# A change to a kernel

A Trainium2 kernel in raw Bass. Each change is traced through the code before it is run; then its result is given, and at the end why.

## The inputs

From the reference program:

~~~python
D_MODEL = 1024
BATCH = 1
SEQ = 512
DEPTH = 1
DEC_BATCH = 8
DEC_SEQ = 1
PAST_LEN = 4096
PAGE_SIZE = 128
PLE_DIM = 256
A_WIDTH = D_MODEL
A_GROUPS = 8
A_GROUP_DIM = A_WIDTH // A_GROUPS
A_CHUNK = 128
GLA_HEADS = 4
GLA_DK = D_MODEL // 2 // GLA_HEADS
GLA_DV = D_MODEL // GLA_HEADS
GLA_RANK = 16
GLA_TAU = 16.0
GLA_CHUNK = 16
PEER_HEADS = 8
PEER_NKEYS = 128
PEER_N = PEER_NKEYS * PEER_NKEYS
PEER_DKEY = 256
PEER_TOPK = 16
PEER_BLOCK = 128
DEEPNORM_ALPHA = (2.0 * DEPTH) ** 0.25
DEEPNORM_BETA = (8.0 * DEPTH) ** -0.25
LN_EPS = 1e-5
IN_SIZES = (A_WIDTH, A_WIDTH, GLA_HEADS * GLA_DK, GLA_HEADS * GLA_DK, GLA_HEADS * GLA_DV, GLA_HEADS * GLA_DV, GLA_RANK, D_MODEL, D_MODEL)
IN_COLS = sum(IN_SIZES)
kernel_name = 'hybrid_gmlp_gla_peer_decoder_step'
_drawn_inputs = setup_inputs
def setup_inputs(seed: int = 0) -> dict:
    key = jax.random.key(seed)
    ks = jax.random.split(key, 32)
    def nrm(k, shape, scale):
        return jax.random.normal(k, shape, jnp.float32) * scale
    return {
        'x_prompt': nrm(ks[0], (BATCH, SEQ, D_MODEL), 1.0),
        'x_sample': nrm(ks[1], (DEC_BATCH, DEC_SEQ, D_MODEL), 1.0),
        'state_gla': nrm(ks[2], (DEPTH, DEC_BATCH, GLA_HEADS, GLA_DK, GLA_DV), 0.5),
        'p_prompt': nrm(ks[3], (DEPTH, BATCH, SEQ, PLE_DIM), 1.0),
        'p_sample': nrm(ks[4], (DEPTH, DEC_BATCH, DEC_SEQ, PLE_DIM), 1.0),
        'w_in': nrm(ks[5], (DEPTH, D_MODEL, IN_COLS), D_MODEL ** -0.5),
        'w_s': nrm(ks[6], (DEPTH, A_GROUPS, A_CHUNK, A_CHUNK), A_CHUNK ** -0.5),
        'b_s': 1.0 + nrm(ks[7], (DEPTH, A_GROUPS, A_CHUNK), 0.1),
        'ln_v_g': 1.0 + nrm(ks[8], (DEPTH, A_WIDTH), 0.05),
        'ln_v_b': nrm(ks[9], (DEPTH, A_WIDTH), 0.02),
        'w_gk': nrm(ks[10], (DEPTH, GLA_RANK, GLA_HEADS * GLA_DK), GLA_RANK ** -0.5),
        'b_gk': nrm(ks[11], (DEPTH, GLA_HEADS * GLA_DK), 0.1),
        'gla_norm_g': 1.0 + nrm(ks[12], (DEPTH, GLA_DV), 0.05),
        'w_br_a': nrm(ks[13], (DEPTH, A_WIDTH, D_MODEL), A_WIDTH ** -0.5),
        'w_br_b': nrm(ks[14], (DEPTH, GLA_HEADS * GLA_DV, D_MODEL), (GLA_HEADS * GLA_DV) ** -0.5),
        'w_o': nrm(ks[15], (DEPTH, D_MODEL, D_MODEL), DEEPNORM_BETA * D_MODEL ** -0.5),
        'ln1_g': 1.0 + nrm(ks[16], (DEPTH, D_MODEL), 0.05),
        'ln1_b': nrm(ks[17], (DEPTH, D_MODEL), 0.02),
        'peer_wq': nrm(ks[18], (DEPTH, D_MODEL, PEER_HEADS * PEER_DKEY), D_MODEL ** -0.5),
        'peer_keys': nrm(ks[19], (DEPTH, PEER_HEADS, 2, PEER_NKEYS, PEER_DKEY // 2), (PEER_DKEY // 2) ** -0.5),
        'peer_u': nrm(ks[20], (DEPTH, PEER_N, D_MODEL), D_MODEL ** -0.5),
        'peer_v': nrm(ks[21], (DEPTH, PEER_N, D_MODEL), DEEPNORM_BETA),
        'ln2_g': 1.0 + nrm(ks[22], (DEPTH, D_MODEL), 0.05),
        'ln2_b': nrm(ks[23], (DEPTH, D_MODEL), 0.02),
        'w_pe': nrm(ks[24], (DEPTH, PLE_DIM, D_MODEL), PLE_DIM ** -0.5),
        'w_pg': nrm(ks[25], (DEPTH, D_MODEL, D_MODEL), D_MODEL ** -0.5),
    }
def setup_inputs(seed=0):
    import zlib
    import numpy as np
    out = dict(_drawn_inputs(seed))
    spreads = {}
    factors = {'ln_v_b': 2.857, 'ln2_b': 3.224}
    for name, (base, spread) in spreads.items():
        noise = np.random.default_rng([zlib.crc32(name.encode()), seed]).standard_normal(out[name].shape)
        drawn = base * np.exp(spread * noise) if base else spread * noise
        out[name] = __import__('jax').numpy.asarray(drawn.astype(out[name].dtype))
    for name, factor in factors.items():
        out[name] = (out[name] * factor).astype(out[name].dtype)
    return out
~~~

## The kernel

This version passes the check below. Parts that the changes do not touch are left out, as marked.

~~~python
import math
from contextlib import ExitStack
import concourse.bass as bass
from concourse import mybir
F32 = mybir.dt.float32
U32 = mybir.dt.uint32
ALU = mybir.AluOpType
ACT = mybir.ActivationFunctionType
AX = mybir.AxisListType
D = 1024
T, S = 512, 8
N = T + S
NT = T // 128
KC = D // 128
G = 8
H, DK, DV, RANK = 4, 128, 256, 16
PH, NK, TOPK = 8, 128, 16
SLOTS = PH * TOPK
EPS = 1e-5
ALPHA = 2.0 ** 0.25
TAU = 16.0
NEG = -3.0e38
BC = 256
BLOCKS = [f"{name}{i}" for name, width in (("q", H * DK), ("k", H * DK), ("v", D), ("va", D), ("ua", D), ("r", D),
                                           ("ga", D), ("gb", D), ("bra", D), ("brb", D)) for i in range(width // BC)]
TILES = ((0, 1), (2, 3, NT))
NG = (256, 256 + S)
CW = 256 + S
RING = 3
ROUTE_PARTS = 7
AHEAD = 4
UB, VB = 6, 8
PAIR = 2 * TOPK
ITERS = NT * PH
SAMPLE_ROUTES_AT = 21
SAMPLE_DOTS_AT, SAMPLE_SUMS_AT = 26, 28
REST_AT = {0: 18, 1: 20, 2: 27, NT: 30}
def group(j):
    return 0 if j < 2 else 1
def rows(j):
    return 128 if j < NT else S
def cols(j):
    return slice(128 * j, 128 * j + rows(j))
def local(j):
    return slice(128 * (j % 2), 128 * (j % 2) + 128) if j < NT else slice(256, CW)
def columns(g, name):
    return [("job", g, name, i, c) for i in range(2 if name in ("q", "k") else 4) for c in range(2)]
def natural(g, name, i):
    return [("job", g, name, i, j) for j in TILES[g]]
def weave(a, b):
    out, done = [], 0
    for i, e in enumerate(a):
        out.append(e)
        upto = (i + 1) * len(b) // len(a)
        out += b[done:upto]
        done = upto
    return out
def mixers(g):
    j0, j1 = TILES[g][:2]
    q = columns(g, "q")
    out = [("job", g, "low", 0)] + q[:2] + [("job", g, "decay", h) for h in range(H)] + [("soft", g)] + q[2:]
    out += [("scan", g)] + columns(g, "k")
    v = [natural(g, "v", i) for i in range(4)]
    out += v[0] + [("decays", j0)] + v[1] + [("decays", j1)] + v[2] + ([("decays", NT)] if g else []) + v[3]
    r = columns(g, "r")
    att, o, kv, ot = ({j: [("job", g, name, i, j) for i in range(2)] for j in TILES[g]} for name in ("att", "o", "kv", "ot"))
# ... lines 67 to 82 left out
    ua = columns(g, "ua")
    vln = [("vln", j, part) for j in TILES[g] for part in range(2)]
    out += weave(ua, vln)
    out += weave(columns(g, "ga"), [("job", g, "z", half, j) for j in TILES[g] for half in range(2)])
    out += columns(g, "bra")
    return out
def out_rows(g):
    return [("job", g, "wo", i, j) for i in range(4) for j in TILES[g]]
def queries(g):
    return [("job", g, "wq", i, j) for i in range(PH) for j in TILES[g]]
def cost(e):
    if e[0] == "job":
        return {"low": 1.5, "decay": 1.0, "wo": 3.8, "wq": 3.8, "att": 1.2, "o": 1.6, "kv": 1.0, "ot": 1.0, "z": 2.0,
                "outer": 1.4, "os": 3.2, "sk": 1.0, "t1": 1.0, "t2": 1.0}.get(e[2], 3.6)
    return 1.0
def spread_over(events, first, last):
    table, total, run = {}, sum(cost(e) for e in events), 0.0
    start = first[0] * TOPK + first[1]
    n = last[0] * TOPK + last[1] - start + 1
    for e in events:
        at = start + min(int(run / total * n), n - 1)
        table.setdefault(divmod(at, TOPK), []).append(e)
        run += cost(e)
    return table
def turn(g, name, j):
    return [("job", g, name, half, j) for half in range(2)]
def rest(j):
    return turn(1, "t2", j) + [("job", 1, w, s, j) for s in range(4) for w in ("pg", "pe")]
def choice(j, h):
    parts = [("route", j, h, part) for part in range(ROUTE_PARTS)]
    return parts[:2] + [("q turn", j, h), ("scores", j, h)] + parts[2:]
def choices_at():
    table = {}
    def put(events, step, slots):
        for e, k in zip(events, slots):
            table.setdefault(divmod(TOPK * step + k, TOPK), []).append(e)
    for r in range(1, ITERS):
        if r == 1:
            put(choice(0, 1), -1, (1, 2, 2, 3, 4, 5, 6, 7, 8))
        elif r - 3 in range(SAMPLE_ROUTES_AT - 1, SAMPLE_ROUTES_AT + 2):
            put(choice(*divmod(r, PH)), r - 3, (8, 9, 10, 11, 12, 13, 14, 15, 15))
        elif r == 2 * PH:
            put(choice(*divmod(r, PH)), r - 3, (7, 9, 10, 11, 13, 15, 16, 18, 20))
        else:
            put(choice(*divmod(r, PH)), r - 3, (5, 7, 8, 10, 12, 14, 16, 18, 20))
    for half in range(2):
        put(choice(NT, half), SAMPLE_ROUTES_AT + half, (0, 1, 2, 3, 4, 5, 6, 7, 7))
    put([("samples",)], SAMPLE_ROUTES_AT + 1, (7,))
    return table
def plan():
    x1 = [[("x1", j, part) for part in range(2)] for j in range(NT + 1)]
    wo, wq = out_rows(0), queries(0)
    out = mixers(0) + wo[:7] + x1[0][:1] + wo[7:] + x1[0][1:] + turn(0, "t1", 0) + wq[:1]
    out += choice(0, 0)
    out += x1[1] + turn(0, "t1", 1) + wq[1:2]
    second = out_rows(1) + [e for j in TILES[1] for e in x1[j]]
    second += [e for j in TILES[1] for e in turn(1, "t1", j)]
    wq2 = queries(1)
    behind = spread_over(wq[2:] + mixers(1) + second + wq2[:1], (-1, 0), (13, 6))
    behind.update(spread_over(wq2[1:], (13, 10), (15, 15)))
    for j, at in REST_AT.items():
        for k, e in enumerate(rest(j)):
            behind.setdefault((at, k + 2), []).append(e)
    choices = choices_at()
    for n in range(-1, ITERS + 1):
        for k in range(TOPK):
            if n == SAMPLE_DOTS_AT and k % 2 == 0:
                out.append(("sample dot", k // 2))
            if n == SAMPLE_SUMS_AT and k == 0:
                out.append(("sample weights",))
            if n == SAMPLE_SUMS_AT and k in (3, 11):
                out += [("job", 1, "ssum", s, k // 8) for s in range(2)]
            if n == SAMPLE_SUMS_AT and k in (13, 15):
                out.append(("x2", NT, k // 2 - 6))
            if n + 1 < ITERS:
                out.append(("dots", n + 1, k))
            if n > PH and n % PH == 1 and k in (1, 3):
                out.append(("x2", n // PH - 1, k // 2))
            if n in range(ITERS) and k == 1:
                out.append(("weights", n))
                if n % 2:
                    out.append(("spread", n // 2))
            if n >= 1 and k % 4 == 3:
                out.append(("sums", n - 1, k - 3))
            b = (TOPK * (n - SAMPLE_DOTS_AT) + k + 1) // 2
            if k % 2 and b in range(S):
                out += [("job", 1, "row", b, s) for s in range(2)]
            out += choices.get((n, k), [])
            out += behind.get((n, k), [])
        if n + 1 < ITERS:
            out.append(("gelu", n + 1))
    out += [("x2", NT - 1, part) for part in range(2)] + rest(NT - 1)
    return out
PLAN = plan()
JOB = {e: n for n, e in enumerate(e for e in PLAN if e[0] == "job")}
ON_DVE = ("kv", "ot", "outer", "brb", "z", "bra", "wo", "pe", "row", "ssum")
ACT_DONE = {e: n + 1 for n, e in enumerate(e for e in JOB if e[2] not in ON_DVE)}
DVE_DONE = {e: n + 1 for n, e in enumerate(e for e in JOB if e[2] in ON_DVE)}
JOB_AT = list(JOB)
BANKS = 3
FIRST = 32 - S
def stream_of(g):
    order = [(name, 2 if name in ("q", "k") else 4) for name in ("q", "k", "v", "r", "gb", "brb", "va", "ua", "ga", "bra")]
    out = [(g, name, i) for name, n in order for i in ((2, 3, 0, 1) if name == "gb" else range(n))]
    out += [(g, "wo", i, half) for i in range(2) for half in range(2)]
    return out + [(g, "wq", i, half) for i in range(PH // 2) for half in range(2)]
STREAM = stream_of(0) + stream_of(1)
AT = {b: s for s, b in enumerate(STREAM)}
def last_job(b):
    return max(n for e, n in JOB.items() if e[1:3] == b[:2] and e[3] // (2 if b[1] in ("wo", "wq") else 1) == b[2])
def numbers(keys):
    return {k: n for n, k in enumerate(keys)}
ROUTE = numbers(e[1:3] for e in PLAN if e[0] == "route" and e[3] == 0)
LN = numbers(e[:2] for e in PLAN if e[0] in ("vln", "x1", "x2") and e[2] == 0)
X2 = numbers(e[1] for e in PLAN if e[0] == "x2" and e[2] == 0)
REST = numbers(e[4] for e in PLAN if e[0] == "job" and e[2:4] == ("pe", 3))
PT_IN = {j: sum(16 if i == NT else 128 for i in list(REST)[:REST[j] + 1]) for j in REST}
U_SAMPLE, V_SAMPLE = (SAMPLE_DOTS_AT + 1) * TOPK, (SAMPLE_SUMS_AT - 1) * TOPK
def u_number(n, k):
    before = k // 2 + 1 if n == SAMPLE_DOTS_AT + 1 else S if n > SAMPLE_DOTS_AT else 0
    return n * TOPK + k + before
def u_sample(b):
    return U_SAMPLE + 3 * b
def v_number(n, k):
    before = 4 * (1 + k // 8) if n == SAMPLE_SUMS_AT - 1 else S if n >= SAMPLE_SUMS_AT else 0
    return n * TOPK + k + before
def v_sample(b):
    return V_SAMPLE + b % 4 + 12 * (b // 4)
def tokens_of(k):
    return 8 * (k % 4) + k // 4
def decoder_step(nc, x_all, x_t, state, p_t, w_blk, w_gkl, w_gk, b_gk, ws_t, ws0, b_s, lnv_g, lnv_b, gn_g,
                 w_o, ln1_g, ln1_b, w_q, keys_t, u_tab, v_tab, ln2_g, ln2_b, w_pe, w_pg,
                 y_all, st_p, st_s, cv_p, cv_s):
    with ExitStack() as ctx:
        def sem(name):
            return ctx.enter_context(nc.semaphore(name))
        def tensor(name, shape, dt=F32):
            return ctx.enter_context(nc.sbuf_tensor(name, shape, dt))
        WORDS = 51944
# ... lines 222 to 224 left out
        placed = []
        def at(off, *shape, dtype=F32):
            n = math.prod(shape)
            assert off + n <= WORDS, (off, n)
            placed.append(off)
            t = nc.alloc_sbuf_tensor_at(f"at{off}_{len(placed)}", [128, *shape], dtype, offset=base + 4 * off)
            return t[(slice(None),) * (1 + len(shape))]
        place = [0]
        def room(n):
            place[0] += n
            return place[0] - n
        def take(*shape):
            return at(room(math.prod(shape)), *shape)
        TW = KC * CW
        O_RING = room(RING * 2048)
        ring = [at(O_RING + 2048 * i, KC, BC) for i in range(RING)]
        ring_wide = [at(O_RING + 2048 * i, KC // 2, 512) for i in range(RING)]
        keysT = take(2 * PH, NK)
        O_X1 = room((NT + 1) * D)
        x1 = at(O_X1, NT + 1, D)
        O_LNA = room(2 * D)
        lna_g, lna_b = at(O_LNA, D), at(O_LNA + D, D)
        qS = at(O_LNA, 2, 256)
        ln2g, ln2b = take(D), take(D)
        wsT = take(G, 128)
        Sst = take(H, DV)
        gkl, wgk = take(CW)[0:RANK], take(H * DK)[0:RANK]
        gl = take(KC, RANK)
        bsrow = take(G * 128)[0:1]
        ubuf = [take(D) for _ in range(UB)]
        vbuf = [take(D) for _ in range(VB)]
        wpadV = [take(PAIR, 32) for _ in range(2)]
        Q = [take(PH, 256) for _ in range(2)]
        onehot = take(2, TOPK, TOPK)
        scores = onehot.rearrange("p a b c -> p (a b c)")[:, 0:2 * NK].rearrange("p (a b) -> p a b", a=2)
        cand = onehot.rearrange("p a b c -> p (a b c)")[:, 2 * NK:2 * NK + TOPK * TOPK]
        qT = take(2, 128)
        O_X, O_QK, O_R = room(TW), room(TW), room(TW)
        xT, qkT, rT = (at(o, KC, CW) for o in (O_X, O_QK, O_R))
        gbT, x1T, uaT = qkT, qkT, rT
        O_L = room(2592)
        logT, gaT = at(O_L, H, CW), at(O_L, KC, CW)
        Ep, Em = at(O_L + H * CW, H, 128), at(O_L + H * CW + 512, H, 128)
        o_at = O_L + H * CW
        oN = [at(o_at, H, DV), at(O_X1 + 2 * D, H, DV)]
        attS, knat = at(o_at + 1024, 2, 128), at(o_at + 1280, 2, 128)
        knatS = at(o_at + 1024, H, 128)[0:S]
        kpad = at(O_L, S, 128)[0:S]
        S0 = at(O_X1 + 2 * D, S, DV)
        mask, ones = take(128), take(128)
        aP = take(128)
        assert place[0] == WORDS, place[0]
        wpg = [at(O_RING, KC, 512), at(O_QK, KC, 512)]
        sg, pT = at(O_RING + 4096, D), at(O_RING + 5120, 2, 128)
        wpe = at(O_X, 2, D)
        x2T = at(O_L, KC, 128)
        idxS, gatesS = at(O_L + 1024, 2, TOPK, dtype=U32), at(O_L + 1056, 2, TOPK)
        idxT, gateT = at(O_L + 1088, PAIR, dtype=U32), at(O_L + 1120, PAIR)
        wpad = at(O_L + 1280, S, S)
        hS, aS = (at(O_L + 1344 + S * i, S) for i in range(2))
        hS2 = at(O_L + 1376, 2, S)
        def values(j):
            return x1[:, 2 + j % 2, :] if j < NT else x1[:, NT, :]
        def q_of(j, h):
            return Q[j % 2][:, h, :] if j < NT else qS[:, h, :]
# ... lines 290 to 292 left out
        wgt, wT = tensor("wgt", [128, 2, PAIR]), tensor("wT", [128, 2, PAIR])
        idxV = [tensor(f"idxV{i}", [128, PAIR], U32) for i in range(4)]
        vals, e12 = (tensor(n, [128, 2, TOPK]) for n in ("vals", "e12"))
        abf = vals
# ... lines 297 to 315 left out
        Y = ctx.enter_context(nc.psum_tensor("Y", [128, 2, 512], F32))
        PJ = ctx.enter_context(nc.psum_tensor("PJ", [128, BANKS, 512], F32))
        R = ctx.enter_context(nc.psum_tensor("R", [128, 512], F32))
        XD = ctx.enter_context(nc.psum_tensor("XD", [128, 1024], F32))
# ... lines 320 to 333 left out
        var_ok, sd_ok, vn_ok, m_ok, x1_ok, x2_ok = (sem(n) for n in ("var_ok", "sd_ok", "vn_ok", "m_ok", "x1_ok", "x2_ok"))
        varr_ok, sdr_ok, nmr_ok, qn_ok, qt_done, qt_ok, s_done, sc_ok, exp_in, exp_ok, route_ok, idxv_ok = (sem(n) for n in (
            "varr_ok", "sdr_ok", "nmr_ok", "qn_ok", "qt_done", "qt_ok", "s_done", "sc_ok", "exp_in", "exp_ok", "route_ok", "idxv_ok"))
        u_in = [sem(f"u_in{i}") for i in range(UB)]
        v_in = [sem(f"v_in{i}") for i in range(VB)]
# ... lines 339 to 344 left out
        def _(sp):
            def load_block(s):
                b = STREAM[s]
                if s >= RING:
                    sp.wait_ge(pj_done, last_job(STREAM[s - RING]) + 1)
                if b[1] == "wo":
                    sp.dma_start(ring_wide[s % RING], w_o[b[2]][:, 4 * b[3]:4 * b[3] + 4, :]).then_inc(blk_in[s % RING], 16)
                elif b[1] == "wq":
                    sp.dma_start(ring_wide[s % RING], w_q[b[2]][:, 4 * b[3]:4 * b[3] + 4, :]).then_inc(blk_in[s % RING], 16)
                else:
                    sp.dma_start(ring[s % RING], w_blk[BLOCKS.index(f"{b[1]}{b[2]}")]).then_inc(blk_in[s % RING], 16)
            def load_v_norm():
                sp.dma_start(lna_g, lnv_g.partition_broadcast(128)).then_inc(lnv_in, 16)
                sp.dma_start(lna_b, lnv_b.partition_broadcast(128)).then_inc(lnv_in, 16)
            def load_p(j):
                if j == NT:
                    sp.dma_start(pT[:, :, 0:S], p_t[:, :, cols(j)]).then_inc(pt_in, 16)
                    return
                for c in range(2):
                    natural_order = p_t[:, c, cols(j)].rearrange("p (j b i) -> p b j i", j=4, b=4)
                    for b in range(4):
                        sp.dma_start(pT[:, c, 32 * b:32 * b + 32].rearrange("p (j i) -> p j i", j=4),
                                     natural_order[:, b]).then_inc(pt_in, 16)
# ... lines 368 to 387 left out
            for s, b in enumerate(STREAM):
                both.setdefault(last_job(b), []).append(s)
            rest_order = list(REST)
            for e in PLAN:
                if e[0] == "job":
# ... lines 393 to 395 left out
                    if e == ("job", 0, "ga", 3, 1):
                        sp.wait_ge(pj_done, JOB[e] + 1)
                        sp.dma_start(xT, x_t[:, :, 256:N]).then_inc(x2_in, 16)
                    if e == ("job", 1, "wq", PH - 1, NT):
                        sp.wait_ge(pj_done, JOB[e] + 1)
                        for i in range(2):
# ... lines 402 to 423 left out
                    if e[2:4] == ("pe", 3):
# ... lines 425 to 432 left out
                        else:
                            natural_order = y_all[cols(j), :].rearrange("(j c i) d -> c j i d", j=4, c=4)
                            for c in range(4):
                                sp.dma_start(natural_order[c], x1[32 * c:32 * c + 32, j, :]).then_inc(y_out, 16)
                elif e[0] == "vln" and e[2] == 1:
                    j = e[1]
                    if j >= 3:
# ... lines 440 to 442 left out
                        sp.wait_ge(vn_ok, j + 1)
                        sp.dma_start(lna_g, ln1_g.partition_broadcast(128)).then_inc(ln1_in, 16)
                        sp.dma_start(lna_b, ln1_b.partition_broadcast(128)).then_inc(ln1_in, 16)
                elif e == ("x1", 1, 1):
                    sp.wait_ge(x1_ok, 2)
                    load_v_norm()
            sp.wait_ge(stp_out, 16)
            sp.wait_ge(cv_out, 32)
            sp.wait_ge(s0_out, 16 * H)
            sp.wait_ge(y_out, 16 * (4 * NT + 1))
        @block.gpsimd
        def _(pool):
            pool.memset(ident[:, :], 0.0).then_inc(pool_chain, 1)
            pool.memset(mask, 1.0).then_inc(pool_chain, 1)
            pool.memset(ones, 1.0).then_inc(const_ok, 1)
            pool.memset(qpad[:, :, :], 0.0).then_inc(const_ok, 1)
            pool.iota(iotau[:, :], pattern=[[1, TOPK]], base=0, channel_multiplier=0).then_inc(pool_chain, 1)
            pool.wait_ge(pool_chain, 3)
            pool.tensor_copy(iota16[:, :], iotau[:, :]).then_inc(const_ok, 1)
            pool.affine_select(out=ident[:, :], in_=ident[:, :], compare_op=ALU.not_equal, fill=1.0, base=0,
                               pattern=[[-1, 128]], channel_multiplier=1).then_inc(const_ok, 1)
            pool.affine_select(out=mask, in_=mask, compare_op=ALU.is_ge, fill=0.0, base=0,
                               pattern=[[1, 128]], channel_multiplier=-1).then_inc(const_ok, 1)
            def gather_u(m, rows_of):
                if m >= UB:
                    pool.wait_ge(u_used, m - UB + 1)
                pool.indirect_dma_start(ubuf[m % UB], None, u_tab, bass.IndirectOffsetOnAxis(rows_of, 0)).then_inc(
                    u_in[m % UB], 16)
            def gather_v(m, rows_of):
                if m >= VB:
                    pool.wait_ge(v_used, m - VB + 1)
                pool.indirect_dma_start(vbuf[m % VB], None, v_tab, bass.IndirectOffsetOnAxis(rows_of, 0)).then_inc(
                    v_in[m % VB], 16)
            for n in range(-1, ITERS + 1):
                if n + 1 < ITERS:
                    pool.wait_ge(route_ok, ROUTE[divmod(n + 1, PH)] + 1)
                if n == SAMPLE_DOTS_AT:
                    pool.wait_ge(ids_ok, 2)
                if n >= 1:
                    pool.wait_ge(idxv_ok, (n - 1) // 2 + 1)
                for k in range(TOPK):
                    if n == SAMPLE_DOTS_AT and k % 2 == 0:
                        gather_u(u_sample(k // 2), idxT[:, FIRST + k // 2:FIRST + k // 2 + 1])
                    if n == SAMPLE_SUMS_AT and k % 8 == 0:
                        for b in range(k // 2, k // 2 + 4):
                            gather_v(v_sample(b), idxT[:, FIRST + b:FIRST + b + 1])
                    if n + 1 < ITERS:
                        gather_u(u_number(n + 1, k), idx[:, (n + 1) % AHEAD, k:k + 1])
                    if n >= 1:
                        g = tokens_of((n - 1) % 2 * TOPK + k)
                        gather_v(v_number(n - 1, k), idxV[(n - 1) // 2 % 4][:, g:g + 1])
        @block.scalar
        def _(act):
            chain = [0]
            def link(ins):
                chain[0] += 1
                ins.then_inc(act_chain, 1)
                act.wait_ge(act_chain, chain[0])
            def evacuate(e):
                _, g, name, i, c = e if len(e) == 5 else (*e, None)
                ng = NG[g]
                src = PJ[:, JOB[e] % BANKS, :]
                act.wait_ge(pj_done, JOB[e] + 1)
                if name == "low":
                    act.activation(gkl[:, 0:ng], src[0:RANK, 0:ng], ACT.Copy).then_inc(pj_act, 1)
                elif name == "decay":
                    act.activation(logT[:, i, 0:ng], src[:, 0:ng], ACT.Identity, bias=bgk[:, i:i + 1]).then_inc(pj_act, 1)
                elif name in ("q", "k"):
                    act.activation(qkT[:, (0 if name == "q" else H) + 2 * i + c, 0:ng], src[:, 0:ng], ACT.Copy,
                                   scale=DK ** -0.5 if name == "q" else 1.0).then_inc(pj_act, 1)
                elif name == "r":
                    if (i, c) == (0, 0):
                        act.wait_ge(mid_ok, g + 1)
                    act.activation(rT[:, 2 * i + c, 0:ng], src[:, 0:ng], ACT.Silu).then_inc(pj_act, 1)
                elif name == "gb":
                    act.activation(gbT[:, 2 * i + c, 0:ng], src[:, 0:ng], ACT.Sigmoid).then_inc(pj_act, 1)
                elif name == "ua":
                    act.activation(uaT[:, 2 * i + c, 0:ng], src[:, 0:ng], ACT.Gelu_apprx_tanh).then_inc(pj_act, 1)
                elif name == "ga":
                    act.activation(gaT[:, 2 * i + c, 0:ng], src[:, 0:ng], ACT.Sigmoid).then_inc(pj_act, 1)
                elif name == "v":
                    p = rows(c)
                    act.activation(values(c)[0:p, BC * i:BC * i + BC], src[0:p, 0:BC], ACT.Copy).then_inc(pj_act, 1)
                elif name == "va":
                    p = rows(c)
                    if g and i == 0:
                        act.wait_ge(s0_out, 16 * H)
                    act.activation(values(c)[0:p, BC * i:BC * i + BC], src[0:p, 0:BC], ACT.Gelu_apprx_tanh).then_inc(pj_act, 1)
                elif name == "wq":
# ... lines 532 to 537 left out
                    if g:
                        act.wait_ge(qt_done, ROUTE[c - 2, PH - 1] + 1)
                    act.activation(q_of(c, i), src[:, 0:256], ACT.Copy).then_inc(pj_act, 1)
                elif name == "att":
# ... lines 542 to 558 left out
            def soft_logs(g):
                act.wait_ge(pj_act, ACT_DONE["job", g, "decay", H - 1])
                tmp, src = rT[:, 0:H, 0:NG[g]], logT[:, :, 0:NG[g]]
                link(act.activation(tmp, src, ACT.Abs))
                link(act.activation(tmp, tmp, ACT.Exp, scale=-1.0))
                act.activation(tmp, tmp, ACT.Ln, bias=1.0).then_inc(soft_part, 1)
# ... lines 565 to 581 left out
            def head_outputs(j, first, n, p, src):
                for i in range(n):
                    last = act.activation(oN[j % 2][0:p, first + i, :], src[0:p, i * DV:(i + 1) * DV], ACT.Square,
                                          accum_out=ss[0:p, j % 2, first + i:first + i + 1])
                link(last)
                act.activation(oN[j % 2][0:p, first:first + n, :], src[0:p, 0:n * DV].rearrange("p (a b) -> p a b", a=n),
                               ACT.Copy).then_inc(pj_act, 1)
            def route(j, h, part):
                r, q = ROUTE[j, h], q_of(j, h)
                if part == 0:
                    act.wait_ge(varr_ok, r + 1)
                    act.activation(sdR[:, :], mvR[:, :, 1:2].rearrange("p a b -> p (a b)"), ACT.Sqrt).then_inc(sdr_ok, 1)
                elif part == 1:
                    act.wait_ge(nmr_ok, r + 1)
                    for i in range(2):
                        half = q[:, 128 * i:128 * i + 128]
                        act.activation(half, half, ACT.Identity, scale=rsR[:, i:i + 1],
                                       bias=mvR[:, i, 0:1]).then_inc(qn_ok, 1)
                elif part == 5:
                    act.wait_ge(exp_in, r + 1)
                    act.activation(ex[:, :], top[:, :], ACT.Exp, bias=soft[:, 0:1],
                                   accum_out=soft[:, 1:2]).then_inc(exp_ok, 1)
            def turned(j, h):
                r = ROUTE[j, h]
                act.wait_ge(qt_done, r + 1)
                act.activation(qT, R[:, 0:256].rearrange("p (a b) -> p a b", a=2), ACT.Copy).then_inc(qt_ok, 1)
            def take_scores(j, h):
                r = ROUTE[j, h]
                act.wait_ge(s_done, r + 1)
                if r:
                    act.wait_ge(route_ok, r)
                act.activation(scores, R[:, 256:512].rearrange("p (a b) -> p a b", a=2), ACT.Copy).then_inc(sc_ok, 1)
            def spread(m):
                act.wait_ge(w_ok, m + 1)
                if m >= 2:
                    act.wait_ge(v_used, v_number(2 * m - 3, TOPK - 1) + 1)
                act.wait_ge(ap_ok, 2)
                for j in range(4):
                    b = slice(32 * j, 32 * j + 32)
                    dst = wpadV[m % 2].rearrange("p a b -> p (a b)").rearrange("p (c x) -> p c x", c=4)
                    last = act.activation(dst[b, :, 8 * j:8 * j + 33 * 7 + 1:33],
                                          wT[b, m % 2, :].rearrange("p (c i) -> p c i", c=4), ACT.Copy)
                last.then_inc(wpv_ok, 1)
            act.wait_ge(small_in, 32)
            for e in PLAN:
                what, args = e[0], e[1:]
                if what == "job":
                    if e in ACT_DONE:
                        evacuate(e)
                elif what == "soft":
                    soft_logs(*args)
                elif what == "decays":
                    decays(*args)
                elif what == "rms":
                    j = args[0]
                    p = rows(j)
                    act.wait_ge(ms_ok, j + 1)
                    act.activation(sdO[0:p, :], ss[0:p, j % 2, :], ACT.Sqrt).then_inc(sdo_ok, 1)
                elif what in ("vln", "x1", "x2") and args[1] == 0:
                    p, i = rows(args[0]), int(what == "x2")
                    act.wait_ge(var_ok, LN[what, args[0]] + 1)
                    act.activation(sd[i][0:p, :], mv[i][0:p, 1:2], ACT.Sqrt).then_inc(sd_ok, 1)
                elif what == "route":
                    route(*args)
                elif what == "q turn":
                    turned(*args)
                elif what == "scores":
                    take_scores(*args)
                elif what == "gelu":
                    n = args[0]
                    act.wait_ge(h_ok, n + 1)
# ... lines 653 to 659 left out
        def _(v):
            chain = [0]
            def count(ins):
                chain[0] += 1
                ins.then_inc(dve_chain, 1)
            def link(ins):
                count(ins)
                v.wait_ge(dve_chain, chain[0])
# ... lines 668 to 672 left out
            def constants():
                v.wait_ge(ws_in, 16)
                v.wait_ge(row_in, 48)
                v.tensor_tensor(wsT, wsT, mask.unsqueeze(1).broadcast_to([128, G, 128]), ALU.mult).then_inc(cst_v, 1)
                v.tensor_copy(bs0[:, :, :], bsrow.rearrange("p (a b) -> p a b", a=G)[:, :, 0:1].broadcast_to(
                    [1, G, S])).then_inc(cst_v, 1)
                v.tensor_tensor(dg[:, :, :], ident[0:S, 0:S].unsqueeze(1).broadcast_to([S, G, S]),
                                w00[:, :].unsqueeze(2).broadcast_to([S, G, S]), ALU.mult).then_inc(cst_v, 1)
            def scan(g):
                v.wait_ge(soft_part, g + 1)
                ng = NG[g]
                link(v.scalar_tensor_tensor(out=logT[:, :, 0:ng], in0=logT[:, :, 0:ng], scalar=0.0, in1=rT[:, 0:H, 0:ng],
                                            op0=ALU.min, op1=ALU.subtract))
                for j in TILES[g][:2]:
                    for h in range(H):
                        c = logT[:, h, local(j)]
                        count(v.tensor_tensor_scan(c, ones, c, 0.0, ALU.mult, ALU.add))
                v.wait_ge(dve_chain, chain[0])
                def column(c):
                    return logT[:, :, c:c + 1].rearrange("p a b -> p (a b)")
                j0, j1 = TILES[g][:2]
                for j in (j0, j1):
                    m = column(128 * (j % 2) + 63)
                    count(v.tensor_scalar(mid[:, j, 0, :], m, -1.0 / TAU, None, ALU.mult))
                    count(v.tensor_scalar(mid[:, j, 1, :], m, 1.0 / TAU, None, ALU.mult))
                if g:
                    count(v.tensor_copy(fac[:, NT, :], column(63)))
                count(v.tensor_tensor(fac[:, j1, :], column(255), column(191), ALU.subtract))
                link(v.tensor_tensor(fac[:, j0, :], column(127), column(63), ALU.subtract))
                link(v.tensor_tensor(fac[:, j0, :], fac[:, j0, :], column(191), ALU.add))
                v.sem_inc(mid_ok, 1)
# ... lines 704 to 718 left out
            def output_norm(j):
                p = rows(j)
                v.wait_ge(pj_act, ACT_DONE["job", group(j), "o", 1, j] if j < NT else ACT_DONE["job", 1, "os", H - 1, NT])
                v.tensor_scalar(ss[0:p, j % 2, :], ss[0:p, j % 2, :], 1.0 / DV, EPS, ALU.mult, ALU.add).then_inc(ms_ok, 1)
                v.wait_ge(sdo_ok, j + 1)
                link(v.reciprocal(ss[0:p, j % 2, :], sdO[0:p, :]))
                v.tensor_tensor(oN[j % 2][0:p], oN[j % 2][0:p], ss[0:p, j % 2, :].unsqueeze(2).broadcast_to([p, H, DV]),
                                ALU.mult).then_inc(on_ok, 1)
            def sample_head(h):
                v.wait_ge(pj_act, ACT_DONE["job", 1, "sk", 0, NT])
                v.wait_ge(e_ok, NT + 1)
                if h:
                    v.wait_ge(pj_done, JOB["job", 1, "os", h - 1, NT] + 1)
                v.tensor_tensor(kpad, knatS[:, h, :].unsqueeze(1).broadcast_to([S, S, 128]),
                                ident[0:S, 0:S].unsqueeze(2).broadcast_to([S, S, 128]), ALU.mult).then_inc(kpad_ok, 1)
                v.tensor_copy(qpad[:, :, :].rearrange("p a b -> p (a b)")[:, 0:S * S:S + 1],
                              qkT[:, h, 256:CW]).then_inc(kpad_ok, 1)
            def layernorm(what, j, part):
                p, i = rows(j), int(what == "x2")
                t = values(j)[0:p] if what == "vln" else x1[0:p, j, :]
                if part == 0:
                    if what == "vln":
                        v.wait_ge(pj_act, ACT_DONE["job", group(j), "va", 3, j])
                    elif what == "x1":
                        v.wait_ge(pj_dve, DVE_DONE["job", group(j), "wo", 3, j])
                    elif j == NT:
                        v.wait_ge(pj_dve, DVE_DONE["job", 1, "ssum", 1, 1])
                    else:
                        v.wait_ge(y_done, j + 1)
# ... lines 748 to 763 left out
                v.scalar_tensor_tensor(out=t, in0=t, scalar=rs[i][0:p, 0:1], in1=shift[0:p], op0=ALU.mult,
                                       op1=ALU.add).then_inc(done, 1)
            def combine(e):
                _, g, name, i, c = e
                src, n = PJ[:, JOB[e] % BANKS, :], DVE_DONE[e]
# ... lines 769 to 811 left out
                if name == "z":
# ... lines 813 to 816 left out
                    return
                if name == "row":
                    m = u_sample(i)
                    v.wait_ge(u_in[m % UB], 16 * (m // UB + 1))
# ... lines 821 to 828 left out
                    return
                if name == "ssum":
                    t = x1[0:S, NT, 512 * i:512 * i + 512]
                    if c:
                        v.wait_ge(pj_dve, DVE_DONE["job", 1, "ssum", i, 0])
                    v.scalar_tensor_tensor(out=t, in0=t, scalar=1.0 if c else ALPHA, in1=src[0:S, :], op0=ALU.mult,
                                           op1=ALU.add).then_inc(pj_dve, 1)
# ... lines 836 to 859 left out
            def top16(vals16, inds16, src):
                link(v.max(vals16[:, 0:8], src))
                link(v.max_index(inds16[:, 0:8], vals16[:, 0:8], src))
                link(v.match_replace(src, vals16[:, 0:8], src, NEG))
                link(v.max(vals16[:, 8:16], src))
                link(v.max_index(inds16[:, 8:16], vals16[:, 8:16], src))
            def route(j, h, part):
                p, r, q = 128, ROUTE[j, h], q_of(j, h)
                if part == 0:
                    last = h if j < NT else 4 * h + 3
                    v.wait_ge(pj_act, ACT_DONE["job", group(j), "wq", last, j])
# ... lines 871 to 874 left out
                    v.tensor_scalar(mvR[0:p, :, 1:2], mvR[0:p, :, 1:2], EPS, None, ALU.add).then_inc(varr_ok, 1)
                elif part == 1:
                    v.wait_ge(sdr_ok, r + 1)
                    link(v.reciprocal(rsR[0:p, :], sdR[0:p, :]))
                    mean = mvR[:, :, 0:1].rearrange("p a b -> p (a b)")
                    v.scalar_tensor_tensor(out=mean, in0=mean, scalar=-1.0, in1=rsR[:, :], op0=ALU.mult,
                                           op1=ALU.mult).then_inc(nmr_ok, 1)
                elif part == 2:
                    v.wait_ge(sc_ok, r + 1)
                    top16(vals[0:p, 0, :], inds[0:p, 0, :], scores[0:p, 0, :])
                elif part == 3:
                    top16(vals[0:p, 1, :], inds[0:p, 1, :], scores[0:p, 1, :])
                    v.tensor_copy(indf[0:p], inds[0:p])
                elif part == 4:
                    link(v.tensor_tensor(cand[0:p].rearrange("p (a b) -> p a b", a=TOPK),
                                         vals[0:p, 0, :].unsqueeze(2).broadcast_to([p, TOPK, TOPK]),
# ... lines 891 to 893 left out
                    v.sem_inc(exp_in, 1)
                elif part == 5:
                    v.tensor_scalar(abu[0:p, 0, :], topi[0:p], 4, None, ALU.logical_shift_right)
                    link(v.tensor_scalar(abu[0:p, 1, :], topi[0:p], 15, None, ALU.bitwise_and))
# ... lines 898 to 904 left out
                else:
                    v.wait_ge(exp_ok, r + 1)
                    link(v.reciprocal(soft[0:p, 2:3], soft[0:p, 1:2]))
                    m = (j * PH + h) % AHEAD
                    gate_out, idx_out = (gates[:, m, :], idx[:, m, :]) if j < NT else (gatesS[:, h, :], idxS[:, h, :])
                    v.tensor_scalar(gate_out[0:p], ex[0:p, :], soft[0:p, 2:3], None, ALU.mult)
                    link(v.scalar_tensor_tensor(out=idx_out[0:p], in0=e12[0:p, 0, :], scalar=float(NK),
                                                in1=e12[0:p, 1, :], op0=ALU.mult, op1=ALU.add))
                    v.sem_inc(route_ok, 1)
                    if j < NT and h % 2:
                        pair = (j * PH + h) // 2
                        if pair >= 4:
                            v.wait_ge(v_used, v_number(2 * (pair - 4) + 1, TOPK - 1) + 1)
                        v.transpose(idxV[pair % 4][:, :], idx[:, m - 1:m + 1, :].rearrange("p a b -> p (a b)")).then_inc(
                            idxv_ok, 1)
            def dot(n, k):
                m = u_number(n, k)
                if n % PH == 0 and k == 0:
                    v.wait_ge(x1_ok, n // PH + 1)
                    link(v.tensor_copy(XD[:, :], x1[:, n // PH, :]))
                v.wait_ge(u_in[m % UB], 16 * (m // UB + 1))
                t = ubuf[m % UB]
                v.tensor_tensor_reduce(out=t, in0=t, in1=XD[:, :], scale=1.0, scalar=0.0, op0=ALU.mult,
                                       op1=ALU.add, accum_out=hraw[:, n % 2, k:k + 1]).then_inc(u_used, 1)
                if k == TOPK - 1:
                    v.wait_ge(u_used, m + 1)
                    v.sem_inc(h_ok, 1)
            def weights(n):
                m, part = n // 2, slice(n % 2 * TOPK, n % 2 * TOPK + TOPK)
                v.wait_ge(g_ok, n + 1)
                link(v.tensor_tensor(wgt[:, m % 2, part], hact[:, n % 2, :], gates[:, n % AHEAD, :], ALU.mult))
                if n % 2:
                    if m >= 2:
                        v.wait_ge(wpv_ok, m - 1)
                    v.transpose(wT[:, m % 2, :], wgt[:, m % 2, :]).then_inc(w_ok, 1)
            for e in PLAN:
                what, args = e[0], e[1:]
                if what == "job":
                    if e in DVE_DONE and e[2] != "row":
                        combine(e)
                    if e[2] == "att":
                        v.wait_ge(pj_done, JOB[e] + 1)
                        v.tensor_tensor(attS, PJ[:, JOB[e] % BANKS, 0:256].rearrange("p (a b) -> p a b", a=2),
                                        mask.unsqueeze(1).broadcast_to([128, 2, 128]), ALU.mult).then_inc(att_ok, 1)
                elif what == "scan":
                    scan(*args)
                    if args[0] == 0:
                        constants()
                elif what == "decays":
                    decayed(*args)
                elif what == "rms":
                    output_norm(*args)
                elif what == "head":
                    sample_head(*args)
                elif what in ("vln", "x1", "x2"):
                    layernorm(*e)
                elif what == "route":
                    route(*args)
                elif what == "dots":
                    dot(*args)
                elif what == "weights":
                    weights(*args)
                elif what == "samples":
                    v.transpose(idxT, idxS.rearrange("p a b -> p (a b)")).then_inc(ids_ok, 1)
                    v.transpose(gateT, gatesS.rearrange("p a b -> p (a b)")).then_inc(ids_ok, 1)
                    link(v.memset(wpad, 0.0))
                elif what == "sample dot":
                    for half in range(2):
                        combine(("job", 1, "row", args[0], half))
                elif what == "sample weights":
                    v.wait_ge(gs_ok, 1)
                    v.wait_ge(ids_ok, 2)
                    v.tensor_tensor(wpad.rearrange("p a b -> p (a b)")[:, 0:S * S:S + 1], aS, gateT[:, FIRST:32],
                                    ALU.mult).then_inc(wpad_ok, 1)
        @block.tensor
        def _(pe):
            mm = nc.tensor.matmul
            def block_of(*b):
                s = AT[b]
                pe.wait_ge(blk_in[s % RING], 16 * (s // RING + 1))
                return s % RING
            def job(e):
# ... lines 987 to 989 left out
                if n >= BANKS:
                    if JOB_AT[n - BANKS] in ACT_DONE:
                        pe.wait_ge(pj_act, ACT_DONE[JOB_AT[n - BANKS]])
                    else:
                        pe.wait_ge(pj_dve, DVE_DONE[JOB_AT[n - BANKS]])
                if name == "low":
                    pe.wait_ge(gl_in, 16)
                    if g:
                        pe.wait_ge(x2_in, 16)
                    for k in range(KC):
                        if g == 0 and k % 2 == 0:
                            pe.wait_ge(x_in[k // 2], 16)
                        last = mm(out[0:RANK, 0:ng], gl[:, k, :], xT[:, k, 0:ng], start=k == 0, stop=k == KC - 1)
# ... lines 1003 to 1095 left out
                elif name in ("t1", "t2"):
# ... lines 1097 to 1101 left out
                    for a in range(4):
                        k = 4 * i + a
                        last = nc.tensor.transpose(out[:, a * 128:a * 128 + p], x1[0:p, c, k * 128:(k + 1) * 128],
                                                   ident[0:p, 0:p])
                elif name == "row":
                    pe.wait_ge(x1_ok, NT + 1)
                    last = mm(out, ident[0:S, i:i + 1].broadcast_to([S, 128]), x1[0:S, NT, 512 * c:512 * c + 512], start=True,
# ... lines 1109 to 1116 left out
                else:
                    src = {"bra": uaT, "brb": rT}.get(name, xT)
                    if name == "bra":
                        pe.wait_ge(pj_dve, DVE_DONE["job", g, "z", 1, TILES[g][-1]])
                    elif name == "brb":
                        pe.wait_ge(pj_dve, DVE_DONE["job", g, "ot", 1, TILES[g][-1]])
                    w = ring[block_of(g, name, i)]
                    for k in range(KC):
# ... lines 1125 to 1130 left out
            def turn_queries(j, h):
                r, q = ROUTE[j, h], q_of(j, h)
                pe.wait_ge(qn_ok, 2 * r + 2)
                if r:
                    pe.wait_ge(sc_ok, r)
                for i in range(2):
                    last = nc.tensor.transpose(R[:, i * 128:i * 128 + 128], q[:, 128 * i:128 * i + 128], ident[:, :])
                last.then_inc(qt_done, 1)
            def make_scores(j, h):
# ... lines 1140 to 1150 left out
                last.then_inc(s_done, 1)
            def sums(n, k):
                d = n * TOPK + k
                j, first, final = n // PH, d % SLOTS == 0, d % SLOTS == SLOTS - 4
# ... lines 1155 to 1187 left out
def kernel(**inputs):
# ... lines 1189 to 1192 left out
    def chunked(w, width):
        r, c = w.shape
        return w.reshape(r // 128, 128, c // width, width).transpose(2, 1, 0, 3)
# ... lines 1196 to 1236 left out
    for name, t in ins.items():
        arrays[f"in_{name}"] = np.ascontiguousarray(t)
        aps.append(nc.dram_tensor(f"in_{name}", t.shape, F32, kind="ExternalInput").ap())
    for name, shape in outs.items():
        aps.append(nc.dram_tensor(f"out_{name}", shape, F32, kind="ExternalOutput").ap())
# ... lines 1242 to 1249 left out
~~~

## The check

Each version is built for the chip and then run in the instruction-level simulator with its race detector on. The run must end, and the outputs must be finite and agree with the reference within bounds. A version can fail by a data race, a semaphore race, a deadlock, NaN or inf, wrong values, a read of memory that it has not written, or a refusal by the build. The simulator fills memory that was never written with NaN and refuses most reads of bytes that still belong to an earlier tile.

## Change 1, to the kernel above

~~~diff
--- before.py
+++ after.py
@@ -30,6 +30,7 @@
 ROUTE_PARTS = 7
 AHEAD = 4
 UB, VB = 6, 8
+LAG = 4
 PAIR = 2 * TOPK
 ITERS = NT * PH
 SAMPLE_ROUTES_AT = 21
@@ -119,12 +120,14 @@
     for r in range(1, ITERS):
         if r == 1:
             put(choice(0, 1), -1, (1, 2, 2, 3, 4, 5, 6, 7, 8))
+        elif r == 2:
+            put(choice(0, 2), -1, (9, 10, 11, 12, 13, 14, 16, 18, 20))
         elif r - 3 in range(SAMPLE_ROUTES_AT - 1, SAMPLE_ROUTES_AT + 2):
             put(choice(*divmod(r, PH)), r - 3, (8, 9, 10, 11, 12, 13, 14, 15, 15))
         elif r == 2 * PH:
             put(choice(*divmod(r, PH)), r - 3, (7, 9, 10, 11, 13, 15, 16, 18, 20))
         else:
-            put(choice(*divmod(r, PH)), r - 3, (5, 7, 8, 10, 12, 14, 16, 18, 20))
+            put(choice(*divmod(r, PH)), r - 3, (2, 4, 8, 9, 12, 14, 16, 18, 20))
     for half in range(2):
         put(choice(NT, half), SAMPLE_ROUTES_AT + half, (0, 1, 2, 3, 4, 5, 6, 7, 7))
     put([("samples",)], SAMPLE_ROUTES_AT + 1, (7,))
@@ -143,9 +146,11 @@
     for j, at in REST_AT.items():
         for k, e in enumerate(rest(j)):
             behind.setdefault((at, k + 2), []).append(e)
+            if e[2] == "pe":
+                behind.setdefault((at, k + 4), []).append(("take", e))
     choices = choices_at()
-    for n in range(-1, ITERS + 1):
-        for k in range(TOPK):
+    for n in range(-1, ITERS + 2):
+        for k in range(TOPK if n <= ITERS else LAG):
             if n == SAMPLE_DOTS_AT and k % 2 == 0:
                 out.append(("sample dot", k // 2))
             if n == SAMPLE_SUMS_AT and k == 0:
@@ -156,21 +161,22 @@
                 out.append(("x2", NT, k // 2 - 6))
             if n + 1 < ITERS:
                 out.append(("dots", n + 1, k))
-            if n > PH and n % PH == 1 and k in (1, 3):
-                out.append(("x2", n // PH - 1, k // 2))
+            if PH < n < ITERS and n % PH == 1 and k in (5, 7):
+                out.append(("x2", n // PH - 1, k // 2 - 2))
             if n in range(ITERS) and k == 1:
+                out.append(("gelu", n))
+            if n in range(ITERS) and k == 3:
                 out.append(("weights", n))
                 if n % 2:
                     out.append(("spread", n // 2))
-            if n >= 1 and k % 4 == 3:
-                out.append(("sums", n - 1, k - 3))
+            d = TOPK * (n - 1) + k - 3 - LAG
+            if d % 4 == 0 and d in range(ITERS * TOPK):
+                out.append(("sums", *divmod(d, TOPK)))
             b = (TOPK * (n - SAMPLE_DOTS_AT) + k + 1) // 2
             if k % 2 and b in range(S):
                 out += [("job", 1, "row", b, s) for s in range(2)]
             out += choices.get((n, k), [])
             out += behind.get((n, k), [])
-        if n + 1 < ITERS:
-            out.append(("gelu", n + 1))
     out += [("x2", NT - 1, part) for part in range(2)] + rest(NT - 1)
     return out
 PLAN = plan()
@@ -473,24 +479,26 @@
                     pool.wait_ge(v_used, m - VB + 1)
                 pool.indirect_dma_start(vbuf[m % VB], None, v_tab, bass.IndirectOffsetOnAxis(rows_of, 0)).then_inc(
                     v_in[m % VB], 16)
-            for n in range(-1, ITERS + 1):
+            for n in range(-1, ITERS + 2):
                 if n + 1 < ITERS:
                     pool.wait_ge(route_ok, ROUTE[divmod(n + 1, PH)] + 1)
                 if n == SAMPLE_DOTS_AT:
                     pool.wait_ge(ids_ok, 2)
-                if n >= 1:
-                    pool.wait_ge(idxv_ok, (n - 1) // 2 + 1)
-                for k in range(TOPK):
+                for k in range(TOPK if n <= ITERS else LAG):
                     if n == SAMPLE_DOTS_AT and k % 2 == 0:
                         gather_u(u_sample(k // 2), idxT[:, FIRST + k // 2:FIRST + k // 2 + 1])
-                    if n == SAMPLE_SUMS_AT and k % 8 == 0:
-                        for b in range(k // 2, k // 2 + 4):
-                            gather_v(v_sample(b), idxT[:, FIRST + b:FIRST + b + 1])
                     if n + 1 < ITERS:
                         gather_u(u_number(n + 1, k), idx[:, (n + 1) % AHEAD, k:k + 1])
-                    if n >= 1:
-                        g = tokens_of((n - 1) % 2 * TOPK + k)
-                        gather_v(v_number(n - 1, k), idxV[(n - 1) // 2 % 4][:, g:g + 1])
+                    m, i = divmod(TOPK * (n - 1) + k - LAG, TOPK)
+                    if m not in range(ITERS):
+                        continue
+                    if i == 0:
+                        pool.wait_ge(idxv_ok, m // 2 + 1)
+                    if m == SAMPLE_SUMS_AT - 1 and i % 8 == 0:
+                        for b in range(i // 2, i // 2 + 4):
+                            gather_v(v_sample(b), idxT[:, FIRST + b:FIRST + b + 1])
+                    g = tokens_of(m % 2 * TOPK + i)
+                    gather_v(v_number(m, i), idxV[m // 2 % 4][:, g:g + 1])
         @block.scalar
         def _(act):
             chain = [0]
@@ -940,12 +948,14 @@
             for e in PLAN:
                 what, args = e[0], e[1:]
                 if what == "job":
-                    if e in DVE_DONE and e[2] != "row":
+                    if e in DVE_DONE and e[2] not in ("row", "pe"):
                         combine(e)
                     if e[2] == "att":
                         v.wait_ge(pj_done, JOB[e] + 1)
                         v.tensor_tensor(attS, PJ[:, JOB[e] % BANKS, 0:256].rearrange("p (a b) -> p a b", a=2),
                                         mask.unsqueeze(1).broadcast_to([128, 2, 128]), ALU.mult).then_inc(att_ok, 1)
+                elif what == "take":
+                    combine(args[0])
                 elif what == "scan":
                     scan(*args)
                     if args[0] == 0:
~~~

### Trace

1. The diff, hunk by hunk.
   - `LAG = 4` is new.
   - `choices_at`: route 2 moves to slots 9 to 20 of step -1, and the general routes start at slots 2 and 4. It touches `mvR`, `R`, `scores`, `idx`, `gates`.
   - `plan`, first part: each `pe` job put in through `REST_AT` gains a `("take", e)` two slots later. It touches `PJ` banks and `pj_dve`. The step loop gains step 33 with 4 slots.
   - `plan`, second part: `x2` moves to slots 5 and 7, `gelu` to slot 1, `weights` and `spread` to slot 3, and `sums` run 4 slots later.
   - Pool: the `vbuf` gathers and the `idxv_ok` wait run 4 slots later, the sample gathers with them. It touches `v_used` and `v_in`.
   - Vector: `pe` is dropped from the job branch, and `take` calls `combine`.

2. Routes. A general route r writes its `idx` and `gates` slot r%4 at slot 20 of step r-3, which is step r-2, slot 4. The previous owner is r-4. Its `gates` are read by `weights(r-4)` in step r-4, on the same engine and earlier. Its `idx` row feeds gathers whose data `dots` of r-4 awaited in step r-5. At (0,2), part 5 of route 2 comes before part 0 of route 3. At (0,4), part 6 of route 2 comes before part 1 of route 3. `mvR` of route 2 was consumed long before, at slot 10. Does `wq` of route 2 precede slot 9? `wq[2:]` starts at (-1,0), and its third entry is head 2 of tile 0, a few slots in. Nothing stalls here.

3. `gelu`. Does `dots(n+2)` overwrite `hraw[:, n % 2]` before it is read? `weights(n)` at step n slot 3 does `v.wait_ge(g_ok, n + 1)`, and `dots(n+2)` begins in step n+1 on the same engine. That wait closes the question. `gelu(n)` at slot 1 precedes `weights(n)` at slot 3, so there is no cycle.

4. `spread` and `sums`. `sums(2m,0)` needs 16(n-1)+k-7 = 32m, so n = 2m+1, k = 7. `spread(m)` is at n = 2m+1, k = 3, which is earlier. `spread(m)` waits for the end of `sums(2m-3)`, placed at n = 2m-1, k = 3. The last sum is d = 508 at n = 33, k = 3, inside the 4 extra slots. Final sums of tile j fall at n = 8(j+1)+1, k = 3, and `x2` follows at 5 and 7, ahead of the next tile's first sum at 7. For tile 3, `n < ITERS` hands `x2` to the tail.

5. Vector order of `take`. `rest(j)` has 10 entries at slots 2 to 11. The `pe` jobs sit at 5, 7, 9, 11 and the takes at 7, 9, 11, 13. At slot 7 the take of `pe` 0 was appended before job `pe` 1. The third job after `pe` 0 is `pg` 2 at slot 8, which needs its bank, and the take is earlier. Rows run from (25,15) to (26,13) and `ssum` in step 28, so neither breaks the `DVE_DONE` order of steps 18, 20, 27 and 30.

6. The tail of the plan is `out += [("x2", NT - 1, part) for part in range(2)] + rest(NT - 1)`. `REST_AT` has keys 0, 1, 2 and NT, so tile 3 never passes the loop that adds `take`. Vector's branch `e[2] not in ("row", "pe")` skips its four `pe` jobs. Who then raises `pj_dve` for them? Nobody in the printed Vector loop. With `pe` 0 as job n, `pg` 2 is job n+3, and PE executes `pe.wait_ge(pj_dve, DVE_DONE[JOB_AT[n - BANKS]])`. That value never arrives. ScalarE then waits for `pj_done` of `pg` 2. This is a certain hang, but at the very end of the run.

7. The V ring in the sample step. `ssum` stayed at step 28, k in (3, 11), and is appended at the top of the slot, before `sums`. At n = 28, k = 3 the delayed sum is d = 16·27+3-7 = 428, so `sums(26, 12)`. PE order is therefore `ssum` half 0 first, `sums(26, 12)` after. Formerly `sums(26, 12)` stood at n = 27, k = 15, ahead of it.
   - `v_sample(0..3)` = 432..435, slots 0 to 3. `sums(26,12)` uses numbers 428..431, slots 4 to 7.
   - Before `ssum`, `sums(26,8)` at (27,15) has brought `v_used` to 428. Gathers 432 to 435 wait for 425 to 428, all met, so there is no deadlock at this point.
   - `ssum` consumes 432..435. `v_number` counts the sample rows in the same numbering, so they raise `v_used` to 432 (the increment in `job` is left out, but no later gather wait could be met without it).
   - Pool then runs `gather_v(436)` into slot 4 with `pool.wait_ge(v_used, 429)`. Those counts came from the sample rows, while number 428, still in slot 4, has not been read by `sums(26,12)`.

8. Does anything else hold gather 436 back? Pool's other waits there are `route_ok`, `idxv_ok` for pair 13 and the U ring, and none follows `sums(26,12)`. PE runs matmuls in program order, but that orders only PE; the DMA can start as soon as `ssum` completes. So the DMA write of `vbuf[4]` to `vbuf[7]` (436 to 439, waiting for 429 to 432) is unordered with the matmul reads of 428 to 431. The last of these, 439 waiting for 432, is met the same way.

9. The second half repeats it. At k = 11, `ssum` (444..447) precedes `sums(27,4)` (440..443). `v_used` stands at 440 before it, so 447 may start, and afterwards gather 448 with wait 441 may overwrite slot 0, where 440 is unread. The order is inverted twice.

10. Is it rather a semaphore race? `v_used` is raised only by PE, in order, so its waits are met by a fixed sequence. `v_in[4]` could pass 864 early through gather 436 while PE still has to wait for 864, which is a possible side report. The substance is the overwritten ring buffer.

11. Ranking. Two faults stand: the unordered reuse of `vbuf` in step 28, and the certain hang in the last `rest(3)`. The race detector should meet the first well before the tail. A detector that misses it would leave the hang to be reported. The forecast is a data race on `vbuf`, with the deadlock as the strong alternative.

Verdict before the run: it fails with a data race (chance of passing: 2 in 100).

### Result

The version failed with a data race.

~~~text
RaceCondition: Single-core race (core 0)
READ(at31624_30_78) without proper synchronization with prior op WRITE(at31624_30_78) that updates v_in4 to 880, but this READ only waited on v_in4 >= 864. The prior op is SDMA packets on SWDGE queue 0 (qPoolDynamic) engines 0,1,2,3,4,5,6,7,8,9,10,11,12,13,14,15 (#913 on engine 0).
Prior Instruction I-4151 :  PL DMACopy out=[dt.float32@at31624_30_78_set:[[1024, 128], [1, 1024]]] in=[dt.float32@in_v_tab_set:[[1024, 16384], [1, 1024]], dt.uint32@idxV1_set+4:[[32, 128], [1, 1]], R[Pool_last_index_4149]] queue=qPoolDynamic mode=Copy oob_is_err=True cce_op=AluOpType.bypass single_packet=False ant_dge_precooked=False  update:S[v_in4]+=16
Current Instruction I-15096 :  PE Matmult wait:S[v_in7]>=864 out=[dt.float32@Y_set:[[1024, 32], [1, 512]]] in=[dt.float32@at31624_30_78_set:[[1024, 128], [1, 512]], dt.float32@at36744_35_83_set+96:[[1024, 128], [1, 32]]] start_tensor_calc=False stop_tensor_calc=False tile_size=(128, 32) tile_position=(0, 0) 
~~~

## Trying a fix

Step 7 found it: `v_in4` at 880 is gather 436, the read's 864 is row 428, read by `sums(26, 12)` behind `ssum`. `ssum` must follow that sum; step 9's half must follow `sums(27, 4)`. Step 6's missing tail takes are mended too.

~~~diff
--- before.py
+++ after.py
@@ -156,5 +156,5 @@
             if n == SAMPLE_SUMS_AT and k == 0:
                 out.append(("sample weights",))
-            if n == SAMPLE_SUMS_AT and k in (3, 11):
+            if n == SAMPLE_SUMS_AT and k in (4, 12):
                 out += [("job", 1, "ssum", s, k // 8) for s in range(2)]
             if n == SAMPLE_SUMS_AT and k in (13, 15):
@@ -178,5 +178,9 @@
             out += choices.get((n, k), [])
             out += behind.get((n, k), [])
-    out += [("x2", NT - 1, part) for part in range(2)] + rest(NT - 1)
+    out += [("x2", NT - 1, part) for part in range(2)]
+    for e in rest(NT - 1):
+        out.append(e)
+        if e[2] == "pe":
+            out.append(("take", e))
     return out
 PLAN = plan()
~~~

The read order becomes 428..431, samples 432..435, 436..443, samples 444..447, 448 onward, as Pool numbers them, so each `v_used` count covers the slot being reused. `x2` of the sample tile stays behind the second `ssum`, at slot 13. The tail takes raise `pj_dve` in `DVE_DONE` order, before `pg` 2 needs its bank. No space is added. The risk left is a fault in the late steps or in left-out waits that the first race hid. Chance of passing: 86 in 100.

The patched version passed the check.

The run confirms that the patched plan ends without a race and with right values; the patched version was not run on a chip. It cures both faults. `ssum` stands one slot after the sum it must follow, so no further order is added, and every part of change 1 stays. It gives up only the old slots 3 and 11. Neither hunk was run alone, so the run does not prove that the tail takes were needed.

## Why change 1 failed

`pool.wait_ge(v_used, m - VB + 1)` asks how many rows were read, not which. With no other wait on the slot, the count frees it safely only if the rows read by then include the one that the slot still holds, as they do when PE consumes in number order. Before the change `sums(26, 12)` stood at n = 27, k = 15, ahead of `ssum`. On a chip the DMA could overwrite rows before the matmul reads them, since PE's program order does not hold back a DMA.

The trace in hindsight. The forecast was right, and steps 7 and 8 decided it. Step 7 rests on the left-out `v_used` increment for the sample rows, and says so. Its reason for that increment is overstated: without it, the waits of gathers 436 to 443 could still be met in the changed order, and only those from 444 on could not. The reported race bears the increment out, since without it the wait for 429 would need the reads of `sums(26, 12)` first. The checker words the race through `v_in[4]`, as step 10 half expected, but it does not report that the wait for 864 passed early. The hang of step 6 at `rest(NT - 1)` follows from the printed lines but was never reached. The patched version adds the missing takes there, so its pass does not show the hang. The second inversion of step 9, at k = 11, was not reported either; the patched version removes it.

To carry over. When a change shifts one consumer of a ring whose slots are freed by a running count, recompute the consumption order against the slot numbering wherever a second kind of consumer is interleaved, here `ssum` among `sums`.
